# A change to a kernel

A Trainium2 kernel in Tile. Each change is traced through the code before it is run; then its result is given, and at the end why.

## The inputs

From the reference program:

~~~python
D_MODEL = 1024
BATCH = 1
SEQ = 2048
DEPTH = 1
CHUNK = 64
N_MEM = 256
HEAD_DIM = 64
RWKV_HEADS = 8
RWKV_DIM = RWKV_HEADS * HEAD_DIM
DECAY_LORA = 64
ICLR_LORA = 64
GATE_LORA = 128
POOL_WINDOWS = (2, 4, 8, 16)
POOL_GROUPS = len(POOL_WINDOWS)
POOL_GROUP_DIM = 64
POOL_DIM = POOL_GROUPS * POOL_GROUP_DIM
MEM_HEADS = 4
MEM_DIM = MEM_HEADS * HEAD_DIM
N_BRANCH = 3
RWKV_IN = 3 * RWKV_DIM + DECAY_LORA + ICLR_LORA + GATE_LORA
MIX_IN = RWKV_IN + POOL_DIM + MEM_DIM
D_FF = 2816
CONV_W = 3
NORM_EPS = 1e-6
GN_EPS = 64e-5
kernel_name = "hybrid_rwkv7_pool_memxattn_convffn"
~~~

The reference program's inputs, by name, type and shape:

~~~text
x: float32 [1, 2048, 1024]
mem: float32 [1, 256, 1024]
norm_mix_g: float32 [1, 1024]
w_in_mix: float32 [1, 1024, 2304]
mu_shift: float32 [1, 1792]
w0: float32 [1, 512]
w_lora_b: float32 [1, 64, 512]
a0: float32 [1, 512]
a_lora_b: float32 [1, 64, 512]
g_lora_b: float32 [1, 128, 512]
k_k: float32 [1, 512]
k_a: float32 [1, 512]
r_k: float32 [1, 8, 64]
ln_x_w: float32 [1, 512]
ln_x_b: float32 [1, 512]
pool_w: float32 [1, 4, 64, 64]
pool_scale: float32 [1, 256]
norm_mem_g: float32 [1, 1024]
w_mem_kv: float32 [1, 1024, 512]
w_up_rwkv: float32 [1, 512, 1024]
w_up_pool: float32 [1, 256, 1024]
w_up_mem: float32 [1, 256, 1024]
w_gate: float32 [1, 1024, 3072]
b_gate: float32 [1, 3072]
w_o: float32 [1, 1024, 1024]
norm_ffn_g: float32 [1, 1024]
w_ffn_in: float32 [1, 1024, 5632]
ffn_conv_w: float32 [1, 3, 2816]
ffn_conv_b: float32 [1, 2816]
w_ffn_out: float32 [1, 2816, 1024]
norm_final_g: float32 [1024]
~~~

## The kernel

This version passes the check below.

~~~python
import math
from contextlib import ExitStack
import numpy as np
import concourse.bass as bass
import concourse.tile as tile
from concourse import mybir
from concourse._compat import with_exitstack
F32 = mybir.dt.float32
F32R = mybir.dt.float32r
BF16 = mybir.dt.bfloat16
AF = mybir.ActivationFunctionType
ALU = mybir.AluOpType
AX = mybir.AxisListType
PSUM = bass.MemoryType.PSUM
DRAM = bass.MemoryType.DRAM
P = 128
D = 1024
KB = D // P
TT = 512
NMEM = 256
F = 2816
NF = F // P
C = 64
WINS = (2, 4, 8, 16)
NORM_EPS = 1e-6
GN_EPS = 64e-5
K0 = 0.5 * math.exp(-0.5)
C_CEN, C_TAB, C_INV, C_MLP, C_MMQ, C_ONE, C_END = (
    0, 64, 96, 98, 226, 354, 482)
C_KEEP = C_MLP
def shape_constants():
    c = np.zeros((P, C_END), np.float32)
    r = np.arange(P)
    s, t = (r % C)[:, None], np.arange(C)[None, :]
    c[:, C_MLP:C_MLP + C] = -1.0 * (s < t)
    c[:, C_MLP + C:C_MLP + P] = s <= t
    c[:, C_MMQ:C_MMQ + C] = s < t
    c[:, C_MMQ + C:C_MMQ + P] = s <= t
    same = (r[:, None] // C) == (r[None, :] // C)
    c[:, C_CEN:C_CEN + C] = np.tile(np.eye(C) - 1.0 / C, (2, 1))
    c[:, C_ONE:C_ONE + P] = same
    for j in range(2):
        for half in range(2):
            w = WINS[2 * j + half]
            rows = slice(64 * half, 64 * half + 64)
            c[rows, C_TAB + 16 * j:C_TAB + 16 * j + 16] = 1.0 / np.minimum(np.arange(1, 17), w)
            c[rows, C_INV + j] = 1.0 / w
    return c
ROWS = [("mu_shift", 14), ("w0", 4), ("a0", 4), ("k_k", 4), ("k_a", 4), ("r_k", 4),
        ("ln_x_w", 4), ("ln_x_b", 4), ("pool_scale", 2), ("b_gate", 24),
        ("norm_mix_g", 8), ("norm_mem_g", 8), ("norm_ffn_g", 8), ("norm_final_g", 8)]
WO_TAGS = [("SV", 1), ("LP", 2), ("LP", 2), ("BK", 1)]
XR_TAGS = ("rq", "rta", "rsq", "rrn", "rkk", "rQ", "rys", "ry2")
ROFF = {}
_o = 0
for _n, _k in ROWS:
    ROFF[_n] = _o
    _o += _k
NROW = _o
SK = (4, 0, 2)
FIN = (5, 7, 4, 8)
SEQ = "a0 l x r0 e p0 p1 q0 m0 q1 a1 m1 c0 r1 a2 g0 r2 g1 v0 g2 g3 v1 g4 c1 a3 g5 v2 g6 c2 r3 g7 s v3 g8 g9 v4 g10 g11 v5 g12 g13 c3 v6 g14 g15 v7 k0 k1 k2 k3 k4 k5 k6 k7".split()
P_PW = NROW
P_END = P_PW + 2 * P
@with_exitstack
def block_kernel(ctx: ExitStack, tc, A, out, T=2048):
    nc = tc.nc
    NT = T // TT
    te, ve, sc, gp = nc.tensor, nc.vector, nc.scalar, nc.gpsimd
    def dma(o, i):
        nc.sync.dma_start(o, i)
    const = ctx.enter_context(tc.tile_pool(name="const", bufs=1))
    dram = ctx.enter_context(tc.tile_pool(name="dram", bufs=1, space=DRAM))
    x2d = dram.tile([KB, P, T], F32, name="x2d")
    rs2d = dram.tile([T], F32, name="rs2d")
    ident = const.tile([P, P], F32, name="ident")
    dma(ident, A["eye"])
    pows = const.tile([P, 4], F32, name="pows")
    gp.memset(pows, -0.5)
    epsb = const.tile([P, 3], F32, name="epsb")
    gp.memset(epsb[:, 2:3], NORM_EPS)
    gp.memset(epsb[:, 0:1], 1e-12)
    gp.memset(epsb[:, 1:2], GN_EPS)
    sb = ctx.enter_context(tc.tile_pool(name="sb", bufs=1))
    ps = ctx.enter_context(tc.tile_pool(name="ps", bufs=1, space=PSUM))
    dr = ctx.enter_context(tc.tile_pool(name="dr", bufs=2, space=DRAM))
    def bank(tag, bufs=1):
        return ps.tile([P, 512], F32, tag=tag, name=tag, bufs=bufs)
    def mm_bank():
        return bank("mm", 4)
    def tmp(shape=None, dt=F32):
        return sb.tile(shape or [P, TT], dt, tag="tg", name="tg", bufs=2)
    def rt(n, bufs=1, dt=F32):
        return sb.tile([P, TT], dt, tag="r" + n, name="r" + n, bufs=bufs)
    wo_n = [0]
    last_h = []
    def split_piece(src, n, ring="wsp"):
        raw = sb.tile([P, 512], F32, tag="wraw", name="wraw", bufs=3)
        dma(raw[:, :n], src)
        if ring == "wo":
            tag, bufs = WO_TAGS[wo_n[0] % len(WO_TAGS)]
            wo_n[0] += 1
        else:
            tag, bufs = "wsp", 3
        w = sb.tile([P, 2, 512], F32R, tag=tag, name="wsp", bufs=bufs)
        hi, lo = w[:, 0, :n], w[:, 1, :n]
        with tc.high_priority():
            sc.copy(hi, raw[:, :n])
            gp.tensor_tensor(lo, raw[:, :n], hi.bitcast(F32), ALU.subtract)
        return hi, lo
    preload = {}
    def block_piece(name, blk, k0, kn):
        if (name, blk, k0) in preload:
            return preload.pop((name, blk, k0))
        hi, lo = split_piece(A[name][blk, :, k0 * P:(k0 + kn) * P], kn * P)
        return [(hi[:, j * P:(j + 1) * P], lo[:, j * P:(j + 1) * P]) for j in range(kn)]
    def dense_fm(name, blk, act, kn):
        acc = mm_bank()
        for a in range(0, kn, 4):
            for j, (hi, lo) in enumerate(block_piece(name, blk, a, min(4, kn - a))):
                k = a + j
                te.matmul(acc, hi, act(0, k), start=k == 0, stop=False)
                te.matmul(acc, hi, act(1, k), start=False, stop=False)
                te.matmul(acc, lo, act(0, k), start=False, stop=k == kn - 1)
        return acc
    def dense_acc(acc, ws, act):
        kn = len(ws)
        for k, (hi, lo) in enumerate(ws):
            te.matmul(acc, hi, act(0, k), start=k == 0, stop=False)
            te.matmul(acc, hi, act(1, k), start=False, stop=False)
            te.matmul(acc, lo, act(0, k), start=False, stop=k == kn - 1)
    def token_ss(src, c, tags, tiled=False):
        ss = sb.tile([P, 4], F32, tag="ss", name="ss", bufs=2)
        rows = src.rearrange("(c p) d -> p c d", c=c) if tiled else src.rearrange("(p c) d -> p c d", c=c)
        for j in range(c):
            tag, bufs = tags[j]
            xt = sb.tile([P, D], F32, tag=tag, name="xt", bufs=bufs)
            dma(xt, rows[:, j, :])
            sc.activation(xt, xt, AF.Square, accum_out=ss[:, j:j + 1])
        return ss[:, :c]
    def rstd(ss, c):
        sm = sb.tile([P, 4], F32, tag="sm", name="sm", bufs=2)
        ve.tensor_scalar(sm[:, :c], ss, 1.0 / D, NORM_EPS, ALU.mult, ALU.add)
        rs = sb.tile([P, 4], F32, tag="rs_", name="rs", bufs=2)
        gp.tensor_tensor(rs[:, :c], sm[:, :c], pows[:, :c], ALU.pow)
        return rs[:, :c]
    def rstd_dram(ss, c, dst):
        dma(dst.rearrange("(p c) -> p c", c=c), rstd(ss, c))
    def rows_of(rs, c):
        rb = bank("mx", 2)
        for j in range(c):
            te.matmul(rb[:, j * P:(j + 1) * P], rs[:, j:j + 1].to_broadcast([P, P]), ident, start=True, stop=True)
        return rb
    def bcast(dst, src):
        dma(dst, src.rearrange("(o t) -> o t", o=1).to_broadcast([P, src.shape[0]]))
    def norm_pairs(*args):
        for _ in norm_steps(*args):
            pass
    def norm_steps(src, tok, gain, rsb, tags, dst, lo_pool, hook=None):
        n = tok.stop - tok.start
        for q in range(4):
            tag, bufs = tags[q]
            xf = sb.tile([P, 2, TT], F32, tag=tag, name="xf", bufs=bufs)
            x2 = xf[:, :, :n]
            dma(x2, src[2 * q:2 * q + 2, :, tok].rearrange("k p t -> p k t"))
            for j in range(2):
                ve.scalar_tensor_tensor(x2[:, j], x2[:, j], cc(gain, 2 * q + j), rsb, ALU.mult, ALU.mult)
            if hook is not None:
                hook(q)
            o = dst(q)
            last_h[:] = [sc.copy(o[0], x2), (gp if lo_pool(q) else ve).tensor_tensor(o[1], x2, o[0].bitcast(F32), ALU.subtract)]
            yield
    def h_stats(i, tags):
        rsd = dr.tile([TT], F32, tag="rsd", name="rsd")
        rstd_dram(token_ss(A["x"][i * TT:(i + 1) * TT, :], 4, tags), 4, rsd)
        return rsd
    def build_h(i, rsb, tags, lo_pool, hook=None):
        h = sb.tile([P, 2, KB, TT], F32R, tag="hA", name="h")
        norm_pairs(A["xT"], slice(i * TT, (i + 1) * TT), "norm_mix_g", rsb, tags,
                   lambda q: [h[:, s_, 2 * q:2 * q + 2, :] for s_ in range(2)], lo_pool, hook)
        return lambda s_, k: h[:, s_, k, :]
    XX = [("x", 2)] * 4
    par = const.tile([P, P_END], F32, name="par")
    ss0 = token_ss(A["x"][0:TT, :], 4, [("x", 2), ("x", 2), ("SV", 1), ("BKt", 1)], True)
    dma(par[:, 0:NROW], A["params"][:, 0:NROW])
    col = par[:, 0:NROW]
    pw = par[:, P_PW:P_PW + 2 * P].rearrange("p (j n) -> p j n", j=2)
    def cc(name, b):
        return col[:, ROFF[name] + b:ROFF[name] + b + 1]
    def first_weights(q):
        if q < 3:
            blk, a = ((12, 0), (13, 0), (12, 4))[q]
            preload[("w_in_mix", blk, a)] = block_piece("w_in_mix", blk, a, 4)
    h_next = build_h(0, rows_of(rstd(ss0, 4), 4), [("LP", 2), ("LP", 2), ("BK", 1), ("ya", 1)], lambda q: q == 1, first_weights)
    cst = const.tile([P, C_KEEP], F32, name="cst")
    mask = const.tile([P, 2, P], BF16, name="mask")
    def late_consts():
        dma(par[:, NROW:], A["params"][:, NROW:])
        dma(cst, A["consts"][:, :C_KEEP])
        mk = sb.tile([P, 2 * P], F32, tag="xm", name="mk")
        dma(mk, A["consts"][:, C_MLP:C_ONE])
        sc.copy(mask.rearrange("p a n -> p (a n)"), mk)
        on = sb.tile([P, 2 * P], F32, tag="X", name="on")
        dma(on[:, :P], A["consts"][:, C_ONE:C_END])
        sc.copy(one_r, on[:, :P])
    msk = const.tile([P, TT], BF16, name="msk")
    gp.memset(msk, 1.0)
    gp.memset(msk[:, 0:TT:C], 0.0)
    om = const.tile([P, 14], F32, name="om")
    ve.tensor_scalar(om, col[:, 0:14], -1.0, 1.0, ALU.mult, ALU.add)
    hcol = const.tile([P, ROFF["norm_mix_g"]], F32, name="hcol")
    ve.tensor_scalar(hcol, col[:, :ROFF["norm_mix_g"]], 0.5, None, ALU.mult)
    ka1 = const.tile([P, 4], F32, name="ka1")
    ve.tensor_scalar(ka1, hcol[:, ROFF["k_a"]:ROFF["k_a"] + 4], -1.0, 1.0, ALU.mult, ALU.add)
    def hc(name, b):
        return hcol[:, ROFF[name] + b:ROFF[name] + b + 1]
    kT = const.tile([P, 2, 2, NMEM], F32R, name="kT")
    vM = const.tile([P, 2, 2, NMEM], F32R, name="vM")
    def split(hi, lo, src):
        sc.copy(hi, src)
        ve.tensor_tensor(lo, src, hi.bitcast(F32), ALU.subtract)
    def mm3(out, a, b, start=True, stop=True):
        te.matmul(out, a[0], b[0], start=start, stop=False)
        te.matmul(out, a[1], b[0], start=False, stop=False)
        te.matmul(out, a[0], b[1], start=False, stop=stop)
    one_r = const.tile([P, P], F32R, name="one_r")
    def head_sum(src, hi, lo, out=None):
        sc.copy(hi, src)
        (gp if False else ve).tensor_tensor(lo, src, hi.bitcast(F32), ALU.subtract)
        out = bank("mx", 2) if out is None else out
        te.matmul(out, one_r, hi, start=True, stop=False)
        te.matmul(out, one_r, lo, start=False, stop=True)
        return out
    S = const.tile([P, 4, C], F32, name="S")
    gp.memset(S, 0.0)
    pcar = const.tile([P, 14], F32, name="pcar")
    gp.memset(pcar, 0.0)
    plcar = const.tile([P, 2, 15], F32, name="plcar")
    gp.memset(plcar, 0.0)
    one2 = const.tile([P, 2], F32, name="one2")
    gp.memset(one2, 1.0)
    TBs = [const.tile([P, 8, P], F32, name=f"TB{k}") for k in "ab"]
    for tb in TBs:
        gp.memset(tb, 0.0)
    def load_mem():
        big = sb.tile([P, 4096], F32, tag="macc", name="memw")
        big2 = sb.tile([P, 4096], F32, tag="g16", name="memt")
        mT = big2[:, 0:2048].rearrange("p (k n) -> p k n", k=KB)
        ss = sb.tile([P, 4], F32, tag="ss", name="ss", bufs=2)
        for j in range(2):
            xt = big2[:, 2048 + j * D:2048 + (j + 1) * D]
            dma(xt, A["mem"].rearrange("(p c) d -> p c d", c=2)[:, j, :])
            sc.activation(xt, xt, AF.Square, accum_out=ss[:, j:j + 1])
        rsd = dr.tile([TT], F32, tag="rsd", name="rsd")
        rstd_dram(ss[:, :2], 2, rsd[0:NMEM])
        rsb = sb.tile([P, TT], F32, tag="bonus", name="rsb", bufs=2)
        bcast(rsb[:, :NMEM], rsd[0:NMEM])
        dma(mT, A["memT"].rearrange("k p t -> p k t"))
        dma(big, A["w_mem_kv"])
        for k in range(KB):
            ve.scalar_tensor_tensor(mT[:, k], mT[:, k], cc("norm_mem_g", k), rsb[:, :NMEM], ALU.mult, ALU.mult)
        return big.rearrange("p (k n) -> p k n", k=KB), mT
    def setup_mem(wk, mT):
        for b in range(2):
            acc = bank("mx", 2)
            for k in range(KB):
                te.matmul(acc[:, :NMEM], wk[:, k, b * P:(b + 1) * P], mT[:, k, :], start=k == 0, stop=k == KB - 1)
            split(kT[:, 0, b, :], kT[:, 1, b, :], acc[:, :NMEM])
        for mt in range(2):
            acc = bank("mx", 2)
            for k in range(KB):
                te.matmul(acc[:, :NMEM], mT[:, k, mt * P:(mt + 1) * P], wk[:, k, NMEM:2 * NMEM], start=k == 0, stop=k == KB - 1)
            split(vM[:, 0, mt, :], vM[:, 1, mt, :], acc[:, :NMEM])
    def p_shift(h, blk, o):
        acc = dense_fm("w_in_mix", blk, h, KB)
        raw = sb.tile([P, TT + 2], F32, tag="raw", name="raw", bufs=2)
        gp.tensor_copy(raw[:, 0:1], pcar[:, blk:blk + 1])
        sc.copy(raw[:, 1:TT + 1], acc)
        gp.tensor_copy(pcar[:, blk:blk + 1], raw[:, TT:TT + 1])
        s = tmp()
        sc.activation(s, acc, AF.Identity, scale=om[:, blk:blk + 1])
        ve.scalar_tensor_tensor(o, raw[:, 0:TT], cc("mu_shift", blk), s, ALU.mult, ALU.add)
        return o
    def pool_branch(i, h, ybc, j, scr):
        acc = dense_fm("w_in_mix", 14 + j, h, KB)
        W = TT + 15
        raw, a, b = (scr[:, n * W:(n + 1) * W] for n in range(3))
        gp.tensor_copy(raw[:, 0:15], plcar[:, j, :])
        sc.copy(raw[:, 15:W], acc)
        gp.tensor_copy(plcar[:, j, :], raw[:, TT:W])
        hi = slice(64, 128)
        ve.tensor_tensor(a[:, 1:W], raw[:, 1:W], raw[:, 0:W - 1], ALU.add)
        if j == 0:
            ve.tensor_tensor(b[hi, 3:W], a[hi, 3:W], a[hi, 1:W - 2], ALU.add)
        else:
            ve.tensor_tensor(b[:, 3:W], a[:, 3:W], a[:, 1:W - 2], ALU.add)
            ve.tensor_tensor(a[:, 7:W], b[:, 7:W], b[:, 3:W - 4], ALU.add)
            ve.tensor_tensor(b[hi, 15:W], a[hi, 15:W], a[hi, 7:W - 8], ALU.add)
        ve.tensor_copy(b[0:64, 15:W], a[0:64, 15:W])
        d = a[:, 0:TT]
        ve.scalar_tensor_tensor(d, b[:, 15:W], cst[:, C_INV + j:C_INV + j + 1], raw[:, 15:W], ALU.mult, ALU.subtract)
        if i == 0:
            ve.tensor_tensor(d[:, 0:16], b[:, 15:31], cst[:, C_TAB + 16 * j:C_TAB + 16 * j + 16], ALU.mult)
            ve.tensor_tensor(d[:, 0:16], d[:, 0:16], raw[:, 15:31], ALU.subtract)
        yp = bank("mx", 2)
        te.matmul(yp, pw[:, j, :], d, start=True, stop=True)
        sc.activation(ybc[:, 0, j, :], yp, AF.Identity, scale=cc("pool_scale", j))
        ve.scalar_tensor_tensor(ybc[:, 1, j, :], yp, cc("pool_scale", j), ybc[:, 0, j, :].bitcast(F32), ALU.mult, ALU.subtract)
    def mem_q(h, b):
        acc = dense_fm("w_in_mix", 16 + b, h, KB)
        qt = sb.tile([P, 2, TT], F32R, tag="x", name="qt", bufs=2)
        q = [qt[:, n] for n in range(2)]
        split(q[0], q[1], acc)
        return q
    def mem_branch(q, ybc, b, scr):
        PT = sb.tile([P, 2, 2, 2, TT], F32R, tag="macc", name="PT")
        for qp in range(2):
            sb2 = [bank("mx", 2), bank("mx", 2)]
            for t in range(2):
                tk = slice((2 * qp + t) * P, (2 * qp + t + 1) * P)
                for hh in range(2):
                    hs = slice(64 * hh, 64 * hh + 64)
                    mm3(sb2[hh][:, t * NMEM:(t + 1) * NMEM], [x_[hs, tk] for x_ in q], [kT[hs, s_, b, :] for s_ in range(2)])
            for hh in range(2):
                s = sb2[hh]
                mx = sb.tile([P, 2], F32, tag="mmx", name="mmx", bufs=2)
                ve.tensor_reduce(mx, s.rearrange("p (h n) -> p h n", h=2), AX.X, ALU.max)
                nb = sb.tile([P, 2], F32, tag="mnb", name="mnb", bufs=2)
                ve.tensor_scalar(nb, mx, -0.125, None, ALU.mult)
                sm = sb.tile([P, 2], F32, tag="msm", name="msm", bufs=2)
                pr = scr[:, (2 + hh) * TT:(3 + hh) * TT]
                for t in range(2):
                    ns = slice(t * NMEM, (t + 1) * NMEM)
                    sc.activation(pr[:, ns], s[:, ns], AF.Exp, bias=nb[:, t:t + 1], scale=0.125, accum_out=sm[:, t:t + 1])
                rc = sb.tile([P, 2], F32, tag="mrc", name="mrc", bufs=2)
                ve.reciprocal(rc, sm)
                for t in range(2):
                    ns = slice(t * NMEM, (t + 1) * NMEM)
                    ve.tensor_scalar(pr[:, ns], pr[:, ns], rc[:, t:t + 1], None, ALU.mult)
                tp = bank("mx", 2)
                for j in range(4):
                    te.transpose(tp[:, j * P:(j + 1) * P], pr[:, j * P:(j + 1) * P], ident)
                pv = [PT[:, s_, hh, :, 2 * qp * P:(2 * qp + 2) * P].rearrange("p m (t n) -> p t m n", t=2) for s_ in range(2)]
                split(pv[0], pv[1], tp.rearrange("p (t m n) -> p t m n", t=2, m=2))
        o = bank("mx", 2)
        for hh, rows in ((1, P), (0, C)):
            for mb in range(2):
                mm3(o[:rows], [vM[:, s_, mb, b * P:b * P + rows] for s_ in range(2)], [PT[:, s_, hh, mb, :] for s_ in range(2)],
                    mb == 0, mb == 1)
        sc.copy(ybc[:, 0, 2 + b, :], o)
        ve.tensor_tensor(ybc[:, 1, 2 + b, :], o, ybc[:, 0, 2 + b, :].bitcast(F32), ALU.subtract)
    def rwkv(i, b, rs, ks, vs, twd, sgd, ya, Z):
        H0, H1 = slice(0, 64), slice(64, 128)
        bc = slice(b * P, (b + 1) * P)
        lraw = sb.tile([P, 2 * P], F32, tag="lraw", name="lraw")
        dma(lraw, A["lora"][b])
        lw = sb.tile([P, 3 * P], F32R, tag="lw", name="lw")
        sc.copy(lw[:, :2 * P], lraw)
        for n, hs in ((0, H0), (1, H1)):
            ve.tensor_tensor(lw[hs, 2 * P:], lraw[hs, n * P:(n + 1) * P], lw[hs, n * P:(n + 1) * P].bitcast(F32), ALU.subtract)
        gl = sb.tile([P, P], F32, tag="gl", name="gl", bufs=2)
        dma(gl, A["glora"][b])
        def lora(n, hs):
            z = bank("mx", 2)
            te.matmul(z, lw[:, n * P:(n + 1) * P], twd[:, n], start=True, stop=False)
            te.matmul(z, lw[hs, 2 * P:], twd[hs, n], start=False, stop=True)
            return z
        zw = lora(0, H0)
        q = rt("q")
        sc.activation(q, zw, AF.Tanh, bias=hc("w0", b), scale=0.5)
        za = lora(1, H1)
        ta = rt("ta")
        sc.activation(ta, za, AF.Tanh, bias=hc("a0", b), scale=0.5)
        sq = rt("sq")
        sc.activation(sq, ks, AF.Square, scale=cc("k_k", b))
        ss = head_sum(sq, rt("kk", dt=F32R), rt("rn", dt=F32R))
        rn = rt("rn")
        sc.activation(rn, ss, AF.Ln, bias=epsb[:, 0:1])
        sc.activation(rn, rn, AF.Exp, scale=-0.5)
        kk = rt("kk")
        ve.scalar_tensor_tensor(kk, ks, cc("k_k", b), rn, ALU.mult, ALU.mult)
        ve.tensor_scalar(q, q, 1.0, None, ALU.add)
        Q = rt("Q")
        def v3(t):
            return t.rearrange("p (c t) -> p c t", t=C)
        ve.tensor_tensor_scan(Q, msk, q, 0.0, ALU.mult, ALU.add)
        qc = sb.tile([P, 8], F32, tag="qc", name="qc", bufs=2)
        ve.tensor_copy(qc, v3(Q)[:, :, C - 1])
        dC = sb.tile([P, 8], F32, tag="dC", name="dC", bufs=2)
        sc.activation(dC, qc, AF.Exp, scale=-K0)
        ve.tensor_tensor(v3(Q), v3(Q), qc.unsqueeze(2).to_broadcast([P, 8, C]), ALU.subtract)
        ve.tensor_tensor(q, Q, q, ALU.subtract)
        sc.activation(q, q, AF.Exp, scale=-K0)
        e3 = rt("rn")
        sc.activation(e3, Q, AF.Exp, scale=-K0)
        sc.activation(Q, Q, AF.Exp, scale=K0)
        e1, e2 = q, Q
        kf = rt("sq")
        ve.tensor_scalar(kf, ta, hc("k_a", b), ka1[:, b:b + 1], ALU.mult, ALU.add)
        ve.tensor_tensor(kf, kf, ks, ALU.mult)
        ve.scalar_tensor_tensor(ta, ta, 1.0, kk, ALU.add, ALU.mult)
        E = Z[:, b % 2]
        BK = sb.tile([P, 8, P], F32, tag="BK", name="BK")
        for hh, hs in ((0, H0), (1, H1)):
            ve.tensor_tensor(E[hs, :, 0, hh, :], v3(kk)[hs], v3(e1)[hs], ALU.mult)
            ve.scalar_tensor_tensor(BK[hs, :, hh * C:hh * C + C], v3(ta)[hs], 0.5, v3(e2)[hs], ALU.mult, ALU.mult)
            gp.tensor_tensor(E[hs, :, 1, hh, :], v3(rs)[hs], v3(e3)[hs], ALU.mult)
            ve.tensor_tensor(BK[hs, :, (1 - hh) * C:(1 - hh) * C + C], v3(kf)[hs], v3(e2)[hs], ALU.mult)
        LP = sb.tile([P, 8, P], F32, tag="LP", name="LP", bufs=2)
        SV = sb.tile([P, 2, 8, C], F32, tag="SV", name="SV", bufs=1)
        for u in range(2):
            cs = slice(4 * u, 4 * u + 4)
            mxs = [bank("mx", 2), bank("mx", 2)]
            with ExitStack() as both:
                for c in range(4):
                    for hh, hs in ((1, H1), (0, H0)):
                        mm = te.matmul(mxs[hh][:, c * P:(c + 1) * P], BK[hs, 4 * u + c, :], E[hs, 4 * u + c, :, hh, :], start=True, stop=True)
                        both.enter_context(tc.issue_after(mm.ins))
            m3 = [m.rearrange("p (c t) -> p c t", c=4) for m in mxs]
            m4 = [m.rearrange("p (c g t) -> p c g t", c=4, g=2) for m in mxs]
            mlp = mask[:, 0].unsqueeze(1).to_broadcast([P, 4, P])
            mmq = mask[:, 1].rearrange("p (g t) -> p g t", g=2).unsqueeze(1).to_broadcast([P, 4, 2, C])
            ve.tensor_tensor(LP[H0, cs], m3[0][H0], mlp[H0], ALU.mult)
            ve.tensor_tensor(LP[H1, cs], m3[1][H1], mlp[H1], ALU.mult)
            ve.tensor_tensor(E[H1, cs, :, 0, :], m4[0][H1], mmq[H1], ALU.mult)
            ve.tensor_tensor(E[H0, cs, :, 1, :], m4[1][H0], mmq[H0], ALU.mult)
        rk = kf
        ve.scalar_tensor_tensor(rk, rs, cc("r_k", b), kf, ALU.mult, ALU.mult)
        bs = head_sum(rk, rt("ta", dt=F32R), rt("kk", dt=F32R))
        bonus = sb.tile([P, TT], F32, tag="bonus", name="bonus", bufs=2)
        ve.tensor_tensor(bonus, bs, vs, ALU.mult)
        Ld = dr.tile([4, 8, 32, 32], F32, tag="Ld", name="Ld")
        for hd in range(4):
            p0 = 32 * hd
            c0 = 32 * (hd % 2)
            dma(Ld[hd].rearrange("c s t -> s c t"), LP[p0:p0 + 32, :, c0:c0 + 32])
        As = sb.tile([P, 32, 32], F32, tag="x", name="As", bufs=2)
        dma(As.rearrange("p s t -> p (s t)"),
            Ld.rearrange("a c s t -> (a c) (s t)").unsqueeze(1).to_broadcast([32, 4, 1024]))
        ve.memset(As.rearrange("p s t -> p (s t)")[:, 0:1024:33], 1.0)
        X = sb.tile([P, 8, 32], F32, tag="X", name="X")
        dma(X.rearrange("p s t -> p (s t)"), A["xinit"])
        for t in range(1, 32):
            xm = sb.tile([P, 8, 32], F32, tag="xm", name="xm")
            ve.tensor_tensor(xm[:, :, 0:t + 1], X[:, :, 0:t + 1],
                             As[:, 0:t + 1, t].unsqueeze(1).to_broadcast([P, 8, t + 1]), ALU.mult)
            ve.tensor_reduce(X[:, :, t:t + 1], xm[:, :, 0:t + 1], AX.X, ALU.add)
        Xd = dr.tile([4, 8, 32, 32], F32, tag="Xd", name="Xd")
        dma(Xd.rearrange("a c (g s) t -> (a c g) (s t)", s=8), X.rearrange("p s t -> p (s t)"))
        TB = TBs[b % 2]
        for hd in (0, 2, 1, 3):
            dma(TB[32 * hd:32 * hd + 32, :, 32 * hd:32 * hd + 32], Xd[hd].rearrange("c s t -> s c t"))
        return lambda: rwkv_chain(i, b, vs, sgd, gl, ya, E, BK, LP, SV, TB, dC, bonus)
    def rwkv_chain(i, b, vs, sgd, gl, ya, E, BK, LP, SV, TB, dC, bonus):
        H0, H1 = slice(0, 64), slice(64, 128)
        bc = slice(b * P, (b + 1) * P)
        def v3(t):
            return t.rearrange("p (c t) -> p c t", t=C)
        UV = sb.tile([P, 2, 8, C], F32, tag="UV", name="UV")
        vz = bank("ch", 2)
        for c in range(8):
            tk = slice(c * C, c * C + C)
            te.matmul(vz[H1, tk], vs[H0, tk], cst[H0, C_CEN:C_CEN + C], start=True, stop=True)
            te.matmul(vz[H0, tk], vs[H1, tk], cst[H1, C_CEN:C_CEN + C], start=True, stop=True)
        sc.copy(SV[H1, 0], v3(vz)[H1])
        sc.copy(SV[H0, 1], v3(vz)[H0])
        gp.tensor_copy(UV[H1, 0], SV[H1, 0])
        gp.tensor_copy(UV[H0, 1], SV[H0, 1])
        BKt = sb.tile([P, 8, P], F32, tag="BKt", name="BKt")
        for u in range(2):
            kz = bank("ch", 2)
            for c in range(4):
                te.transpose(kz[:, c * P:(c + 1) * P], BK[:, 4 * u + c, :], ident)
            sc.copy(BKt[:, 4 * u:4 * u + 4].rearrange("p c t -> p (c t)"), kz)
        T11 = sb.tile([P, 8, 32], F32, tag="T11", name="T11")
        for p0 in (0, 64):
            ve.transpose(T11[p0:p0 + 32], TB[p0:p0 + 32, :, p0:p0 + 32])
        wz = bank("ch", 2)
        for c in range(8):
            for p0 in (0, 64):
                te.matmul(wz[p0 + 32:p0 + 64, c * 32:c * 32 + 32], LP[p0:p0 + 32, c, 32:64], T11[p0:p0 + 32, c, :],
                          start=True, stop=True, tile_position=(p0, p0 + 32))
        Wt = T11
        for p0 in (32, 96):
            sc.copy(Wt[p0:p0 + 32].rearrange("p c t -> p (c t)"), wz[p0:p0 + 32, 0:256])
        for c in range(8):
            for p0 in (0, 64):
                te.matmul(wz[p0:p0 + 32, 256 + c * 32:288 + c * 32], Wt[p0 + 32:p0 + 64, c, :], TB[p0 + 32:p0 + 64, c, p0 + 32:p0 + 64],
                          start=True, stop=True, tile_position=(p0 + 32, p0))
        for p0 in (0, 64):
            sc.copy(TB[p0:p0 + 32, :, p0 + 32:p0 + 64], wz[p0:p0 + 32, 256:512].rearrange("p (c t) -> p c t", c=8))
        hh_rows = ((0, H0), (1, H1))
        for hh, hs in hh_rows:
            ve.tensor_scalar(SV[hs, hh, 0, :], S[hs, b, :], dC[hs, 0:1], None, ALU.mult)
        for c in range(8):
            ch = bank("ch", 2)
            own = [ch[hs, hh * C:hh * C + C] for hh, hs in hh_rows]
            te.matmul(ch[:, 0:P], E[:, c, 0].rearrange("p h t -> p (h t)"), SV[:, :, c, :], start=True, stop=True)
            Rn = sb.tile([P, C], F32, tag="Rn", name="Rn", bufs=2)
            ve.tensor_scalar(Rn[H0], own[0], -1.0, None, ALU.mult)
            sc.activation(Rn[H1], own[1], AF.Copy, scale=-1.0)
            for hh, hs in hh_rows:
                if c < 7:
                    gp.tensor_scalar(SV[hs, hh, c + 1, :], SV[hs, hh, c, :], dC[hs, c + 1:c + 2], None, ALU.mult)
            te.matmul(ch[:, P:P + C], TB[:, c, :], Rn, start=True, stop=True)
            ve.tensor_copy(UV[H0, 0, c, :], ch[H0, P:P + C])
            sc.copy(UV[H1, 1, c, :], ch[H1, P:P + C])
            te.matmul(ch[:, 2 * P:3 * P], BKt[:, c, :], UV[:, :, c, :], start=True, stop=True)
            for hh, hs in hh_rows:
                got = ch[hs, 2 * P + hh * C:2 * P + hh * C + C]
                if c < 7:
                    nx = SV[hs, hh, c + 1, :]
                    ve.scalar_tensor_tensor(nx, got, dC[hs, c + 1:c + 2], nx, ALU.mult, ALU.add)
                else:
                    ve.tensor_tensor(S[hs, b, :], SV[hs, hh, c, :], got, ALU.add)
        Y = bank("ch", 2)
        for c in range(8):
            for hh, hs in hh_rows:
                te.matmul(Y[hs, c * C:c * C + C], SV[:, hh, c, :], E[:, c, 1, hh, :], start=c == 0, stop=False)
        for c in range(8):
            for hh, hs in hh_rows:
                te.matmul(Y[hs, c * C:c * C + C], UV[hs, hh, c, :], LP[hs, c, C:P], start=False, stop=c == 7)
        ys = rt("ys")
        sc.copy(ys, Y)
        y2 = rt("y2")
        hl = sb.tile([P, 2, TT], F32R, tag="BKt", name="hl")
        sc.activation(y2, ys, AF.Square)
        va = head_sum(y2, hl[:, 0], hl[:, 1], bank("ch", 2))
        sc.activation(y2, va, AF.Ln, bias=epsb[:, 1:2], scale=1.0 / 64)
        sc.activation(y2, y2, AF.Exp, scale=-0.5)
        gz = bank("ch", 2)
        te.matmul(gz, gl, sgd, start=True, stop=True)
        ve.tensor_tensor(ys, ys, y2, ALU.mult)
        ve.scalar_tensor_tensor(ys, ys, cc("ln_x_w", b), bonus, ALU.mult, ALU.add)
        ve.scalar_tensor_tensor(ys, ys, cc("ln_x_b", b), gz, ALU.add, ALU.mult)
        sc.copy(ya[:, 0, b, :], ys)
        ve.tensor_tensor(ya[:, 1, b, :], ys, ya[:, 0, b, :].bitcast(F32), ALU.subtract)
    def ffn_prep(hf, h2):
        h2a = sb.tile([P, 2, KB, TT], F32R, tag="hA", name="h2a")
        h2b = [sb.tile([P, 2, 4, TT], F32R, tag=t, name="h2b") for t in ("macc", "ya")]
        h2.extend((h2a, h2b))
        rsb = sb.tile([P, 2, TT], F32, tag="BKt", name="rsb")
        for t in range(2):
            tok = slice(hf * 1024 + t * TT, hf * 1024 + t * TT + TT)
            bcast(rsb[:, t], rs2d[tok])
            if t == 0:
                dst = lambda q: [h2a[:, s_, 2 * q:2 * q + 2] for s_ in range(2)]
            else:
                dst = lambda q: [h2b[q // 2][:, s_, 2 * (q % 2):2 * (q % 2) + 2] for s_ in range(2)]
            yield from norm_steps(x2d, tok, "norm_ffn_g", rsb[:, t], XX, dst, lambda q: False)
    def acc_view(acc, d, tk):
        t = tk.start // TT
        return acc[d][t][:, tk.start - t * TT:tk.stop - t * TT]
    def finish_sum(hf, acc, tk, ssums):
        for d in range(KB):
            ac = acc_view(acc, d, tk)
            part = ssums[d % 2]
            if d < 2:
                sc.activation(part, ac, AF.Square)
            else:
                sq = tmp()[:, :tk.stop - tk.start]
                sc.activation(sq, ac, AF.Square)
                (gp if d % 2 else ve).tensor_tensor(part, part, sq, ALU.add)
    def finish_rstd(tk, ssums):
        c = (tk.stop - tk.start) // P
        st = bank("mx", 2)
        for j in range(c):
            for k, su in enumerate(ssums):
                te.matmul(st[:, 2 * j:2 * j + 2], su[:, j * P:(j + 1) * P], one2, start=k == 0, stop=k == len(ssums) - 1)
        return rstd(st[:, 0:2 * c:2], c)
    def finish_scale(hf, acc, tk, ssums, o, rs):
        n = tk.stop - tk.start
        on_pool = range(1, KB, 2) if n == TT else (1, 3, 5) if tk.stop < 1024 else (1, 3, 5)
        for d in on_pool:
            ac = acc_view(acc, d, tk)
            sc.activation(ac, ac, AF.Identity, scale=cc("norm_final_g", d))
        rp = rows_of(rs, n // P)[:, :n]
        rb = sb.tile([P, TT], F32, tag="x", name="rb", bufs=2)[:, :n]
        sc.copy(rb, rp)
        for d in range(KB):
            ac = acc_view(acc, d, tk)
            dst = ac if o is None else o[:, d]
            if d in on_pool:
                gp.tensor_tensor(dst, ac, rb, ALU.mult)
            else:
                ve.scalar_tensor_tensor(dst, ac, cc("norm_final_g", d), rp if len(ssums) > 2 else rb, ALU.mult, ALU.mult)
            cols = slice(hf * 1024 + tk.start, hf * 1024 + tk.stop)
            if o is None:
                dma(out[d, :, cols], ac)
            elif d % 2:
                dma(out[d - 1:d + 1, :, cols].rearrange("k p t -> p k t"), o[:, d - 1:d + 1])
    def ffn(prep):
        cwu = sb.tile([P, 132], F32, tag="T11", name="cwu")
        cw = cwu[:, 0:88]
        dma(cw, A["conv"])
        ucar = cwu[:, 88:132].rearrange("p (f c) -> p f c", c=2)
        gp.memset(cwu[:, 88:132], 0.0)
        acc_tags = [("rq", 1), ("rta", 1), ("rsq", 1), ("rrn", 1), ("rkk", 1), ("rQ", 1), ("rys", 1), ("ry2", 1),
                    ("bonus", 2), ("bonus", 2), ("twd", 1), ("sgd", 1), ("rrs", 1), ("rks", 1), ("rvs", 2), ("rvs", 2)]
        for hf in range(T // 1024):
            h2a, h2b = prep
            def hk(s_, t, k):
                return h2a[:, s_, k, :] if t == 0 else h2b[k // 4][:, s_, k % 4, :]
            def dense2(blk):
                ab = [mm_bank(), mm_bank()]
                for q in range(2):
                    ws = block_piece("w_ffn_in", blk, 4 * q, 4)
                    for t in range(2):
                        for j in range(4):
                            k = 4 * q + j
                            te.matmul(ab[t], ws[j][0], hk(0, t, k), start=k == 0, stop=False)
                            te.matmul(ab[t], ws[j][0], hk(1, t, k), start=False, stop=False)
                            te.matmul(ab[t], ws[j][1], hk(0, t, k), start=False, stop=k == KB - 1)
                return ab
            def in_block(f, G):
                ab = dense2(f)
                ucs = []
                for t in range(2):
                    U = sb.tile([P, TT + 2], F32, tag="raw", name="U", bufs=2)
                    gp.tensor_copy(U[:, 0:2], ucar[:, f, :])
                    sc.copy(U[:, 2:TT + 2], ab[t])
                    gp.tensor_copy(ucar[:, f, :], U[:, TT:TT + 2])
                    uc = tmp()
                    ve.tensor_scalar(uc, U[:, 2:TT + 2], cw[:, 44 + f:45 + f], cw[:, 66 + f:67 + f], ALU.mult, ALU.add)
                    ve.scalar_tensor_tensor(uc, U[:, 1:TT + 1], cw[:, 22 + f:23 + f], uc, ALU.mult, ALU.add)
                    ve.scalar_tensor_tensor(uc, U[:, 0:TT], cw[:, f:f + 1], uc, ALU.mult, ALU.add)
                    sc.activation(uc, uc, AF.Gelu)
                    ucs.append(uc)
                ab = dense2(NF + f)
                for t in range(2):
                    tk = slice(TT * t, TT * t + TT)
                    uc = ucs[t]
                    ve.tensor_tensor(uc, uc, ab[t], ALU.mult)
                    sc.copy(G[:, 0, tk], uc)
                    ve.tensor_tensor(G[:, 1, tk], uc, G[:, 0, tk].bitcast(F32), ALU.subtract)
            def w_out(f, n):
                return split_piece(A["w_ffn_out"][f * P:(f + 1) * P, n * 512:(n + 1) * 512], 512, "wo")
            def out_tile(G, ws, d, tk, tag):
                n = tk.stop - tk.start
                a = bank(tag, 4 if tag == "mm" else 2)[:, :n]
                cs = slice(d % 4 * P, (d % 4 + 1) * P)
                for j in range(2):
                    te.matmul(a, ws[j][0][:, cs], G[:, j, 0, tk], start=j == 0, stop=False)
                    te.matmul(a, ws[j][0][:, cs], G[:, j, 1, tk], start=False, stop=False)
                    te.matmul(a, ws[j][1][:, cs], G[:, j, 0, tk], start=False, stop=j == 1)
                ac = acc_view(acc, d, tk)
                ve.tensor_tensor(ac, ac, a, ALU.add)
            tiles = [0]
            def step():
                tiles[0] += 1
                if steps is not None and tiles[0] % SK[0] == SK[1]:
                    next(steps, None)
            def out_group(f0, G, last):
                if not last:
                    for n in range(2):
                        ws = [w_out(f0 + j, n) for j in range(2)]
                        for d in range(4 * n, 4 * n + 4):
                            for t in range(2):
                                out_tile(G, ws, d, slice(t * TT, t * TT + TT), "mm" if f0 == NF - 4 else "ch")
                                step()
                    return
                final = hf + 1 == T // 1024
                if final:
                    fo = sb.tile([P, KB, 1024], F32, tag="hA", name="fo")
                    finals, done = {}, []
                    sqa = sb.tile([P, 8, TT], F32, tag="macc", name="sqa")
                    sqb = sb.tile([P, 2, 8, 256], F32, tag="ya", name="sqb")
                    sqs = {0: sqa, 512: sqb[:, 0], 768: sqb[:, 1]}
                ws = [[w_out(f0 + j, n) for j in range(2)] for n in range(2)]
                for tk in (slice(0, 512), slice(512, 768), slice(768, 1024)) if final else (slice(0, 512), slice(512, 1024)):
                    for d in range(8):
                        out_tile(G, ws[d // 4], d, tk, "mm")
                        if not final:
                            step()
                        if final:
                            sq = finals.setdefault(tk.start, [sqs[tk.start][:, k] for k in range(8)])
                            sc.activation(sq[d], acc_view(acc, d, tk), AF.Square)
                            if d >= 2 and not (tk.stop == 1024 and d >= 6):
                                (gp if d % 2 and tk.stop < 1024 else ve).tensor_tensor(sq[d % 2], sq[d % 2], sq[d], ALU.add)
                            if done:
                                if d == FIN[2 * (tk.stop == 1024)]:
                                    rs_f = finish_rstd(*done[0][:2])
                                if d == FIN[2 * (tk.stop == 1024) + 1]:
                                    finish_scale(hf, acc, *done.pop(), rs_f)
                    if final:
                        done.append((tk, sq[0:2] if tk.stop < 1024 else sq[0:2] + sq[6:8], fo[:, :, tk.start:tk.stop]))
                if final:
                    rs_l = finish_rstd(*done[-1][:2])
                    if len(done) > 1:
                        finish_scale(hf, acc, *done[0], rs_f)
                    finish_scale(hf, acc, *done[-1], rs_l)
            acc = []
            steps = None
            def load_acc():
                for d in range(8):
                    pair = []
                    for t in range(2):
                        tag, bufs = acc_tags[2 * d + t]
                        a = sb.tile([P, TT], F32, tag=tag, name="acc", bufs=bufs)
                        dma(a, x2d[d, :, hf * 1024 + t * TT:hf * 1024 + (t + 1) * TT])
                        pair.append(a)
                    acc.append(pair)
            pend = None
            for f0 in range(0, NF, 2):
                G = sb.tile([P, 2, 2, 1024], F32R, tag="g16" if (f0 // 2) % 2 else "z16", name="G")
                for j in range(2):
                    in_block(f0 + j, G[:, j])
                    if hf > 0 and f0 == 2:
                        old_rs.append(finish_rstd(slice(j * TT, j * TT + TT), old_su[j]))
                if f0 == 0 and hf > 0:
                    old_su, old_rs = [], []
                    for t, tag in ((0, "x"), (1, "BKt")):
                        su = sb.tile([P, 2, TT], F32, tag=tag, name="su", bufs=2 if t == 0 else 1)
                        old_su.append([su[:, k] for k in range(2)])
                        finish_sum(hf - 1, old, slice(t * TT, t * TT + TT), old_su[t])
                if f0 == 2:
                    if hf == 0:
                        x2_stats(NT - 1)
                    else:
                        for t in range(2):
                            tk = slice(t * TT, t * TT + TT)
                            finish_scale(hf - 1, old, tk, old_su[t], None, old_rs[t])
                    load_acc()
                if f0 == NF - 2 and hf + 1 < T // 1024:
                    prep = []
                    steps = ffn_prep(hf + 1, prep)
                    tiles[0] = 0
                    for _ in range(SK[2]):
                        next(steps)
                if pend is not None:
                    out_group(*pend)
                pend = (f0, G, f0 == NF - 2)
            out_group(*pend)
            for _ in steps or ():
                pass
            old = acc
    ssums = {}
    def x2_stats(i):
        ssum = ssums.pop(i)
        st = bank("mx", 2)
        for c in range(4):
            te.matmul(st[:, 2 * c:2 * c + 2], ssum[:, c:TT:4], one2, start=True, stop=True)
        rstd_dram(st[:, 0:8:2], 4, rs2d[i * TT:(i + 1) * TT])
    for i in range(NT):
        h = h_next
        wl = p_shift(h, 12, rt("rs"))
        twd = sb.tile([P, 2, TT], F32R, tag="twd", name="twd")
        sc.activation(wl[0:64], wl[0:64], AF.Tanh)
        for n, hs, ls in ((0, slice(0, 64), slice(64, 128)), (1, slice(64, 128), slice(0, 64))):
            sc.copy(twd[hs, n], wl[hs])
            ve.tensor_tensor(twd[ls, n], wl[hs], twd[hs, n].bitcast(F32), ALU.subtract)
        with ExitStack() as first:
            if i == 0:
                for ins in last_h:
                    first.enter_context(tc.issue_after(ins.ins))
            gd = p_shift(h, 13, rt("ks"))
        sgd = sb.tile([P, TT], F32, tag="sgd", name="sgd")
        sc.activation(sgd, gd, AF.Tanh, scale=0.5)
        ve.tensor_scalar(sgd, sgd, 0.5, 0.5, ALU.mult, ALU.add)
        ya = sb.tile([P, 2, 4, TT], F32R, tag="ya", name="ya")
        Z = sb.tile([P, 2, 8, 2, 2, C], F32, tag="z16", name="Z")
        def rkv(b):
            rs = p_shift(h, b, rt("rs"))
            ks = p_shift(h, 4 + b, rt("ks"))
            return rs, ks, p_shift(h, 8 + b, rt("vs", 2))
        if i == 0:
            late_consts()
        scr = Z[:, 1].rearrange("p a b c d -> p (a b c d)")
        parts, chains, qs, keep = {}, {}, [], {}
        def ybc_():
            if "ybc" not in keep:
                keep["ybc"] = sb.tile([P, 2, 4, TT], F32R, tag="g16", name="ybc")
            return keep["ybc"]
        def macc_():
            if "macc" not in keep:
                keep["macc"] = sb.tile([P, 8, TT], F32, tag="macc", name="macc")
            return keep["macc"]
        tg12 = []
        def gate12(u):
            d, br = u // 2, u % 2 + 1
            z = dense_fm("w_gate", br * KB + d, h, KB)
            tg = tmp()
            sc.activation(tg, z, AF.Tanh, bias=hc("b_gate", br * 8 + d), scale=0.5)
            tg12.append(tg)
        def up12(d):
            ws = block_piece("w_up_pm", d, 0, 4)
            macc, ybc = macc_(), ybc_()
            for n in range(2):
                up = mm_bank()
                tg = tg12.pop(0)
                dense_acc(up, ws[2 * n:2 * n + 2], lambda s_, k: ybc[:, s_, 2 * n + k])
                ve.scalar_tensor_tensor(tg if n else macc[:, d, :], tg, 1.0, up, ALU.add, ALU.mult)
            gp.tensor_tensor(macc[:, d, :], macc[:, d, :], tg, ALU.add)
        tgs = []
        def gate0(d):
            z = dense_fm("w_gate", d, h, KB)
            tg = tmp() if d < 2 else rt(XR_TAGS[d - 2][1:])
            sc.activation(tg, z, AF.Tanh, bias=hc("b_gate", d), scale=0.5)
            tgs.append(tg)
        for tok in SEQ:
            k, n = tok[0], int(tok[1:] or 0)
            if k == "a":
                parts[n] = rkv(n)
            elif k == "r":
                chains[n] = rwkv(i, n, *parts.pop(n), twd, sgd, ya, Z)
            elif k == "c":
                chains.pop(n)()
            elif k == "l":
                if i == 0:
                    mem = load_mem()
            elif k == "e":
                if i == 0:
                    setup_mem(*mem)
            elif k == "x":
                if i > 0:
                    x2_stats(i - 1)
            elif k == "s":
                if i + 1 < NT:
                    rsd_next = h_stats(i + 1, XX)
            elif k == "p":
                pool_branch(i, h, ybc_(), n, scr)
            elif k == "q":
                qs.append(mem_q(h, n))
            elif k == "m":
                mem_branch(qs[n], ybc_(), n, scr)
            elif k == "g":
                gate12(n)
            elif k == "v":
                up12(n)
            else:
                gate0(n)
        macc, ybc = macc_(), ybc_()
        if i + 1 < NT:
            rsb = rt("ys")
            bcast(rsb, rsd_next)
            h_next = build_h(i + 1, rsb, XX, lambda q: False)
        mgs = [sb.tile([P, 2, 4, TT], F32R, tag="z16", name="mgb"), sb.tile([P, 2, 4, TT], F32R, tag="g16", name="mga")]
        for d in range(8):
            tg = tgs[d]
            up = dense_fm("w_up_rwkv", d, lambda s_, k: ya[:, s_, k], 4)
            ve.scalar_tensor_tensor(tg, tg, 1.0, up, ALU.add, ALU.mult)
            ve.tensor_tensor(tg, macc[:, d, :], tg, ALU.add)
            mg = mgs[d // 4]
            sc.activation(mg[:, 0, d % 4, :], tg, AF.Copy, scale=0.5)
            ve.scalar_tensor_tensor(mg[:, 1, d % 4, :], tg, 0.5, mg[:, 0, d % 4, :].bitcast(F32), ALU.mult, ALU.subtract)
        if i + 1 == NT and T >= 1024:
            prep = []
            for _ in ffn_prep(0, prep):
                pass
        ssum = sb.tile([P, TT], F32, tag="bonus", name="ssum", bufs=2)
        for d in range(KB):
            acc = dense_fm("w_o", d, lambda s_, k: mgs[k // 4][:, s_, k % 4], KB)
            xr = rt(XR_TAGS[d][1:])
            dma(xr, A["xT"][d, :, i * TT:(i + 1) * TT])
            ve.tensor_tensor(xr, xr, acc, ALU.add)
            dma(x2d[d, :, i * TT:(i + 1) * TT], xr)
            if d == 0:
                sc.activation(ssum, xr, AF.Square)
            else:
                sq = tmp()
                sc.activation(sq, xr, AF.Square)
                gp.tensor_tensor(ssum, ssum, sq, ALU.add)
        ssums[i] = ssum
    if T >= 1024:
        ffn(prep)
def xinit():
    x = np.zeros((P, 8, 32), np.float32)
    for g in range(4):
        for s in range(8):
            x[g::4, s, 8 * g + s] = 1.0
    return x.reshape(P, 256)
def blocked(w):
    k, n = w.shape
    return np.ascontiguousarray(w.reshape(k // P, P, n // P, P).transpose(2, 1, 0, 3).reshape(n // P, P, k))
def layout(inputs):
    a = {n: np.asarray(v) for n, v in inputs.items()}
    a = {n: v if n == "norm_final_g" else v[0] for n, v in a.items()}
    arrays = {n: blocked(a[n]) for n in ("w_in_mix", "w_gate", "w_up_rwkv", "w_o", "w_ffn_in")}
    arrays["w_up_pm"] = np.concatenate([blocked(a["w_up_pool"]), blocked(a["w_up_mem"])], axis=2)
    arrays["x"], arrays["mem"], arrays["w_ffn_out"] = a["x"], a["mem"], a["w_ffn_out"]
    arrays["xT"] = a["x"].T.reshape(KB, P, -1)
    arrays["memT"] = a["mem"].T.reshape(KB, P, NMEM)
    arrays["w_mem_kv"] = a["w_mem_kv"].reshape(KB, P, 512).transpose(1, 0, 2).reshape(P, KB * 512)
    rows = [a[n].reshape(-1, P) for n, _ in ROWS]
    arrays["conv"] = np.concatenate([a["ffn_conv_w"].reshape(-1, P), a["ffn_conv_b"].reshape(-1, P)]).T
    par = np.zeros((P, P_END), np.float32)
    par[:, :NROW] = np.concatenate(rows).T
    arrays["lora"] = np.stack([np.concatenate([np.tile(a[n][:, b * P:(b + 1) * P], (2, 1)) for n in ("w_lora_b", "a_lora_b")], axis=1)
                               for b in range(4)])
    arrays["glora"] = a["g_lora_b"].reshape(P, 4, P).transpose(1, 0, 2)
    for g in range(4):
        h = 64 * (g % 2)
        c0 = P_PW + (g // 2) * P + h
        par[h:h + 64, c0:c0 + 64] = a["pool_w"][g]
    arrays["params"] = par
    arrays["eye"] = np.eye(P, dtype=np.float32)
    arrays["consts"] = shape_constants()
    arrays["xinit"] = xinit()
    return {"in_" + n: np.ascontiguousarray(v) for n, v in arrays.items()}
def kernel(**inputs):
    import concourse.bacc as bacc
    from concourse.bass_utils import run_bass_kernel_spmd
    nc = bacc.Bacc("TRN2", target_bir_lowering=False, num_devices=1, dynamic_dma_scratch_size=1024)
    arrays = layout(inputs)
    A = {n[3:]: nc.dram_tensor(n, a.shape, mybir.dt.from_np(a.dtype), kind="ExternalInput").ap()
         for n, a in arrays.items()}
    out = nc.dram_tensor("out", (KB, P, 2048), F32, kind="ExternalOutput").ap()
    with tile.TileContext(nc) as tc:
        block_kernel(tc, A, out)
    r = run_bass_kernel_spmd(nc, [arrays], core_ids=[0])
    return np.ascontiguousarray(r.results[0]["out"].reshape(D, 2048).T).reshape(1, 2048, D)
~~~

## The check

Each version is built for the chip and then run in the instruction-level simulator with its race detector on. The run must end, and the outputs must be finite and agree with the reference within bounds. A version can fail by a data race, a semaphore race, a deadlock, NaN or inf, wrong values, a read of memory that it has not written, or a refusal by the build. The simulator fills memory that was never written with NaN and refuses most reads of bytes that still belong to an earlier tile. Tile gives a tile its slot at its first write; tiles of one tag take their slots in the order in which the code first writes them, while other ready work may be reordered; a deadlock over slots is found when the kernel is built. The race detector takes semaphore waits and drains, with what follows from them, as order. Queue order serves between TensorE's matmuls and transposes, except in the row-tile case below; on another engine it does not order a compute instruction's write after an earlier compute instruction's read, whatever the distance. It also counts as data races, when nothing orders them, two engines on one PSUM bank and 32-partition quadrant, reads included; two matmuls from different row tiles of one tiling mode into one bank and quadrant; and two Pool instructions in which different Q7 cores both read or both write the same 16 partitions, the cores being counted from each operand's start partition. A wait on an engine's compute instruction covers its earlier compute instructions. Most reads of SBUF or PSUM bytes last written under another tensor's name are refused, padding included.

## Change 1, to the kernel above

~~~diff
--- before.py
+++ after.py
@@ -49,6 +49,7 @@
 ROWS = [("mu_shift", 14), ("w0", 4), ("a0", 4), ("k_k", 4), ("k_a", 4), ("r_k", 4),
         ("ln_x_w", 4), ("ln_x_b", 4), ("pool_scale", 2), ("b_gate", 24),
         ("norm_mix_g", 8), ("norm_mem_g", 8), ("norm_ffn_g", 8), ("norm_final_g", 8)]
+WB = 4
 WO_TAGS = [("SV", 1), ("LP", 2), ("LP", 2), ("BK", 1)]
 XR_TAGS = ("rq", "rta", "rsq", "rrn", "rkk", "rQ", "rys", "ry2")
 ROFF = {}
@@ -101,18 +102,32 @@
             tag, bufs = WO_TAGS[wo_n[0] % len(WO_TAGS)]
             wo_n[0] += 1
         else:
-            tag, bufs = "wsp", 3
+            tag, bufs = "wsp", WB
         w = sb.tile([P, 2, 512], F32R, tag=tag, name="wsp", bufs=bufs)
         hi, lo = w[:, 0, :n], w[:, 1, :n]
         with tc.high_priority():
             sc.copy(hi, raw[:, :n])
             gp.tensor_tensor(lo, raw[:, :n], hi.bitcast(F32), ALU.subtract)
-        return hi, lo
+        return w, hi, lo
     preload = {}
+    CACHED = {"w_in_mix": 36, "w_gate": 48, "w_up_rwkv": 8, "w_up_pm": 8, "w_o": 16}
+    wcache = {n: dram.tile([k, P, 2, 512], F32R, name="wc_" + n) for n, k in CACHED.items()}
+    kept = set()
     def block_piece(name, blk, k0, kn):
         if (name, blk, k0) in preload:
             return preload.pop((name, blk, k0))
-        hi, lo = split_piece(A[name][blk, :, k0 * P:(k0 + kn) * P], kn * P)
+        place = None
+        if name in CACHED:
+            place = wcache[name][blk * (A[name].shape[2] // 512) + k0 // 4]
+        if (name, blk, k0) in kept:
+            w = sb.tile([P, 2, 512], F32R, tag="wsp", name="wsp", bufs=WB)
+            dma(w, place)
+            hi, lo = w[:, 0], w[:, 1]
+        else:
+            w, hi, lo = split_piece(A[name][blk, :, k0 * P:(k0 + kn) * P], kn * P)
+            if place is not None:
+                dma(place, w)
+                kept.add((name, blk, k0))
         return [(hi[:, j * P:(j + 1) * P], lo[:, j * P:(j + 1) * P]) for j in range(kn)]
     def dense_fm(name, blk, act, kn):
         acc = mm_bank()
@@ -634,7 +649,7 @@
                     sc.copy(G[:, 0, tk], uc)
                     ve.tensor_tensor(G[:, 1, tk], uc, G[:, 0, tk].bitcast(F32), ALU.subtract)
             def w_out(f, n):
-                return split_piece(A["w_ffn_out"][f * P:(f + 1) * P, n * 512:(n + 1) * 512], 512, "wo")
+                return split_piece(A["w_ffn_out"][f * P:(f + 1) * P, n * 512:(n + 1) * 512], 512, "wo")[1:]
             def out_tile(G, ws, d, tk, tag):
                 n = tk.stop - tk.start
                 a = bank(tag, 4 if tag == "mm" else 2)[:, :n]
~~~

### Trace

**Step 1. The hunks in order.**
- Hunk 1 adds `WB = 4`.
- Hunk 2a changes tag `wsp` from 3 to 4 slots of `[P, 2, 512]` F32R. `split_piece` now also returns `w`.
- Hunk 2b adds five DRAM tiles `wc_<name>`, each `[k, P, 2, 512]` in F32R, in pool `dram` with bufs=1. It also adds the set `kept`.
- Hunk 2c changes `block_piece`. A first use of a cached piece runs `dma(place, w)`. A later use runs `dma(w, place)` into a new `wsp` tile. Both go through `nc.sync.dma_start`.
- Hunk 3 makes `w_out` drop the first element of the returned tuple.
- No PSUM bank and no hand-written semaphore is touched.

**Step 2. Space.** One more `wsp` slot costs 2*512*4 = 4096 B per partition. Tiles are taken as padded to 32 B per partition.
- Pool `const`: ident 512, pows 32, epsb 32, par 356*4 = 1424 padded to 1440, cst 416, mask 512, msk 1024, om 64, hcol 288, ka1 32, kT 4096, vM 4096, one_r 512, S 1024, pcar 64, plcar 128, one2 32, TBs 8192. Sum 22496.
- Pool `sb`, first part: tg 4096, the r tags 12*2048 = 24576, wraw 6144, wsp 16384, SV 4096, LP 8192, BK 4096, BKt 4096, ss/sm/rs_ 192, x 8192. Sum 80064.
- Pool `sb`, second part: hA 32768, xm 1024, X 1024, macc, g16, z16 and ya 65536 together, bonus 4096, raw 2*2080 = 4160, the four m tags 256, lraw 1024, lw 1536, gl 1024, qc and dC 128, twd 4096, sgd 2048, UV 4096, T11 1024, Rn 512. Sum 124352.
- Total 22496 + 80064 + 124352 = 226912 B.

Active SBUF is 224 KiB = 229376 B. The kernel asks for `dynamic_dma_scratch_size=1024`, which leaves about 228,200 B. The margin is about 1,300 B, so the fourth slot fits under this padding. A coarser padding could use the margin up, so a small doubt remains.

**Step 3. Does any cache index leave its tile?** `place` is `wcache[name][blk * (A[name].shape[2] // 512) + k0 // 4]`.
- `w_in_mix`: K = 1024 gives factor 2. There are 2304/128 = 18 blocks, and the last piece (17, k0=4) has index 35 of 36.
- `w_gate`: 24 blocks, last index 23*2 + 1 = 47 of 48.
- `w_o`: 8 blocks, last index 15 of 16.
- `w_up_rwkv`: K = 512, factor 1, last index 7 of 8.
- `w_up_pm`: two 256-row matrices joined give K = 512, last index 7 of 8.

Every `kn` is 4, so `hi` and `lo` fill all 512 columns and `dma(place, w)` would read only written bytes. `w_ffn_in` is not in `CACHED`, so its `place` stays None.

**Step 4. Is a cached piece written before it is read?** The first call is made in `first_weights(0)` during `build_h(0, ...)`, for ("w_in_mix", 12, 0). It takes the else branch, stores the piece and adds the key to `kept`. `p_shift(h, 12, ...)` at i=0 then pops the preload. At i=1 the key is in `kept` and no longer in `preload`, so the piece is read back. The same index was written under the same tile name `wc_w_in_mix`. At i=3 it is read again with no write between. Tile tracks the store after `sc.copy(hi, ...)` and the Pool subtraction, and the reload after the store. No ordering fault shows.

**Step 5. Do the five DRAM tiles share one slot?** Each gets its own `name="wc_" + n`. The `TBs` comprehension already holds two bufs=1 tiles live that are told apart only by `name=f"TB{k}"`. That settles how names serve here, so the caches are separate.

**Step 6. Is each new DMA legal for its engine?** The store is `dma(place, w)`, which is `nc.sync.dma_start(o, i)` on the SP queue, so HWDGE. The source `w` is an F32R tile, and `place` is a slice of an F32R DRAM tile. Equal declared dtypes suggest a plain copy. The question is whether HWDGE treats it as one. The Trainium skill's page on DMA bandwidth and descriptors, in its table of features tied to one generation engine, states that a float32r source is read as float32, so a float32r destination always counts as a cast. It also states that a casting DMA is for GpSimd only and that this is enforced at build time. Here the destination is F32R and the issuer is SP. This is therefore a casting DMA on an engine that may not cast.

**Step 7. Could a view remove the dtype before the DMA?** Neither line has a `bitcast`. `place` comes from `wcache[name][...]`, made with `F32R`, and `w` comes from `sb.tile([P, 2, 512], F32R, ...)`. The helper `dma(o, i)` passes both unchanged. The reload `dma(w, place)` has an F32R destination as well and meets the same rule.

The destinations of the earlier DMAs do not contradict this. `raw`, `lraw`, `gl`, `mk`, `on`, `As`, `X`, `TB`, `big`, `mT`, `xr` and `x2d` are all F32. Each F32R tile (such as `lw`, `one_r`, `kT`, `twd`, and `wsp` itself) is filled by an engine instruction. The constant `one_r`, for example, goes through the F32 tile `on` and then `sc.copy(one_r, on[:, :P])`. The change brings in the first F32R DMA destination. The suspicion stands.

**Step 8. When is it met?** `first_weights(0)` is called as the hook at q=0 of `build_h(0, ...)`, while the kernel is being traced. `("w_in_mix", 12, 0)` is not in `kept` and `place` is set, so `dma(place, w)` is issued there. This does not depend on the schedule.

**Step 9. The remaining places.** `w_out` slices `[1:]`, giving `(hi, lo)`, and `out_tile` indexes `ws[j][0]` and `ws[j][1]`, so that use is right. `block_piece` unpacks three values. The reload writes a whole `wsp` tile, and `hi = w[:, 0]`, `lo = w[:, 1]` match the stored layout. Four `wsp` slots loosen slot pressure. Per partition the store moves 2*512 contiguous elements, so descriptor counts stay small.

**Step 10. Weighing.** Indices, ordering, names and tuple shapes hold, and space closes with about 1,300 B spare. The certain fault is the F32R destination of a DMA issued from the SP queue, met at the very first cached weight piece during the build. The tight space total is a lesser doubt and would also end in a refusal. The forecast is that the build refuses the kernel at `dma(place, w)`.

Verdict before the run: the build refuses it (chance of passing: 6 in 100).

### Result

The version was refused by the build.

~~~text
ValueError: only gpsimd can initiate dmas that cast (dtypes that differ, or float32r to float32r), but attempted to cast in_=AP(tensor=Tile(name='wsp_114', shape=VecI64([128, 2, 512]), dtype=dt.float32r, base_partition=0, manual_sbuf_range=None, manual_base_name=None, donated_from=None), offset=0, ap=[[1024, 128], [512, 2], [1, 512]], const_val=None, runtime_checks=(), dep_tracking_offset=None) to out=AP(tensor=Tile(name='wc_w_in_mix_78', shape=VecI64([36, 128, 2, 512]), dtype=dt.float32r, base_partition=0, manual_sbuf_range=None, manual_base_name=None, donated_from=None), offset=3145728, ap=[[1024, 128], [512, 2], [1, 512]], const_val=None, runtime_checks=(), dep_tracking_offset=None)
  line 184, in norm_steps: hook(q)
  line 208, in first_weights: preload[("w_in_mix", blk, a)] = block_piece("w_in_mix", blk, a, 4)
  line 129, in block_piece: dma(place, w)
  line 72, in dma: nc.sync.dma_start(o, i)
~~~

## Trying a fix

Step 6 found it: `wsp_114` and `wc_w_in_mix_78` are both float32r, so `dma(place, w)` counts as a cast, and `nc.sync` issues it. The reload `dma(w, place)` has the same slip. Both need the one engine whose DMAs may cast, gpsimd; the dtypes can stay.

~~~diff
--- before.py
+++ after.py
@@ -122,10 +122,10 @@
         if (name, blk, k0) in kept:
             w = sb.tile([P, 2, 512], F32R, tag="wsp", name="wsp", bufs=WB)
-            dma(w, place)
+            gp.dma_start(w, place)
             hi, lo = w[:, 0], w[:, 1]
         else:
             w, hi, lo = split_piece(A[name][blk, :, k0 * P:(k0 + kn) * P], kn * P)
             if place is not None:
-                dma(place, w)
+                gp.dma_start(place, w)
                 kept.add((name, blk, k0))
         return [(hi[:, j * P:(j + 1) * P], lo[:, j * P:(j + 1) * P]) for j in range(kn)]
~~~

The message names gpsimd as the engine for such a cast, and rounding values already held as float32r changes nothing. Tile still orders store before reload. The new risk is descriptor space: these are the first gpsimd DMAs and the scratch is only 1024 B; one or two contiguous runs per partition make about 128 to 256 descriptors, which should fit. The space total with about 1,300 B spare is still untested. A pass is more likely than not. Chance of passing: 66 in 100.

The patched version passed the check.

The run confirms that both cache DMAs build from `gp` and that the outputs agree; on a chip the patched version was not run. The patch cures the fault: store and reload are issued where a cast is allowed, and cache, indices and `WB = 4` stay. It gives up the sync queue for these transfers, so their descriptors are now generated on the Pool engine, which also computes the `lo` halves. The try says that both DMAs need gpsimd, which is too strict: by the same rule a copy with float32 at both ends, such as a `bitcast(F32)` view of `w` and a cache declared F32, is no cast.

## Why change 1 failed

The deciding rule, given by the message and by the Trainium skill's page on DMA bandwidth and descriptors, is that a float32r destination always casts and that only a DMA issued from gpsimd may cast. Before the change no DMA had an F32R end: DMAs filled F32 tiles such as `raw` and `on`, and engine instructions wrote the F32R ones.

On a chip. The build refuses this version, so no program exists and nothing reaches a chip.

The trace in hindsight. The right cause was reached. Step 6 decided it by testing the dtypes and the issuing queue against the cast rule. Step 7 closed the escape through a view, and Step 8 placed the failure at the hook's first call, as the stack shows. The space total and the cache indices hold when recounted. The patched version keeps `WB = 4`, the five `wc_` names, the indices and the store-then-reload order, so its pass settles the doubts of Steps 2 to 5. That includes the padding doubt in Step 2, where the 32 B padding was an assumption: the pools fit. No second fault was claimed, and none showed.

To carry over. When a change adds a DMA to or from a float32r tile, check the destination dtype and the issuing engine: a float32r destination counts as a cast even from float32r, so it may go out only from gpsimd, as in the patched version, and not from the sync or scalar queue. A copy whose two ends are both float32 is not a cast and is not bound by this rule.
